# Reordering the input-norm pipeline for tiles 9 to 16 inside the first projection chunks, across the load, Pool, Scalar and Vector queues

A Trainium2 kernel in raw Bass, reviewed for correctness before it was run.

## The reference

~~~python
import jax, jax.numpy as jnp
from jax import lax
import numpy as np
D_MODEL = 1024
BATCH = 1
SEQ = 2048
DEPTH = 2
DEC_BATCH = 1
DEC_SEQ = 64
PAST_LEN = 1024
CHUNK = 64
N_MIXERS = 2
E_A = D_MODEL
CONV_W = 31
CONV_STATE = CONV_W - 1
E_B = 2 * D_MODEL
H_B = 8
DH_B = E_B // H_B
SGU_CHUNK = 128
EPS = 1e-6
N_A = (DEPTH + 1) // 2
N_B = DEPTH // 2
kernel_name = "chunk_causal_conformer_gmlp_hybrid_step"
def rmsnorm(x, g):
    xf = x.astype(jnp.float32)
    y = xf * lax.rsqrt(jnp.mean(xf * xf, axis=-1, keepdims=True) + EPS)
    return (y * g.astype(jnp.float32)).astype(x.dtype)
def layernorm(x, g, b):
    xf = x.astype(jnp.float32)
    mu = jnp.mean(xf, axis=-1, keepdims=True)
    xc = xf - mu
    var = jnp.mean(xc * xc, axis=-1, keepdims=True)
    return (xc * lax.rsqrt(var + EPS) * g.astype(jnp.float32) + b.astype(jnp.float32)).astype(x.dtype)
def causal_dwconv(x_pad, w, b):
    out = lax.conv_general_dilated(
        x_pad, w[:, None, :].astype(x_pad.dtype), window_strides=(1,), padding='VALID',
        dimension_numbers=('NWC', 'WIO', 'NWC'), feature_group_count=x_pad.shape[-1])
    return out + b.astype(out.dtype)
def conv_mixer(h, hist, w_in, conv_w, conv_b, ln_g, ln_b, w_out):
    p = h @ w_in
    a, g_glu, z = jnp.split(p, 3, axis=-1)
    c = a * jax.nn.sigmoid(g_glu)
    c_pad = jnp.concatenate([hist.astype(c.dtype), c], axis=1)
    y = causal_dwconv(c_pad, conv_w, conv_b)
    y = jax.nn.silu(layernorm(y, ln_g, ln_b)) * jax.nn.silu(z)
    return y @ w_out, c_pad[:, -CONV_STATE:]
def block_causal_mask(n):
    cid = jnp.arange(n) // CHUNK
    return cid[None, :] <= cid[:, None]
def sgu_mixer(h, chunk_len, w_in, ln_g, ln_b, w_s, s_bias, w_out):
    B, T, _ = h.shape
    p = h @ w_in
    uv = jax.nn.gelu(p[..., :2 * E_B], approximate=False)
    z = p[..., 2 * E_B:]
    u, v = jnp.split(uv, 2, axis=-1)
    v = layernorm(v, ln_g, ln_b)
    nc = T // chunk_len
    u5 = u.reshape(B, nc, chunk_len, H_B, DH_B)
    v5 = v.reshape(B, nc, chunk_len, H_B, DH_B)
    ws = jnp.where(block_causal_mask(chunk_len)[None], w_s[:, :chunk_len, :chunk_len], 0).astype(v.dtype)
    mixed = jnp.einsum('gij,bcjgd->bcigd', ws, v5)
    mixed = mixed + jnp.transpose(s_bias[:, :chunk_len]).astype(v.dtype)[None, None, :, :, None]
    s = (u5 * mixed).reshape(B, T, E_B) * jax.nn.silu(z)
    return s @ w_out, v
def setup_inputs(seed: int = 0) -> dict:
    key = jax.random.key(seed)
    ks = jax.random.split(key, 20)
    f32 = jnp.float32
    n = jax.random.normal
    return {
        "x_prompt": n(ks[0], (BATCH, SEQ, D_MODEL), f32),
        "x_sample": n(ks[1], (DEC_BATCH, DEC_SEQ, D_MODEL), f32),
        "state_conv": n(ks[2], (N_A, DEC_BATCH, CONV_STATE, E_A), f32) * 0.5,
        "pre_norm_g": 1.0 + 0.02 * n(ks[3], (DEPTH, D_MODEL), f32),
        "post_norm_g": 1.0 + 0.02 * n(ks[4], (DEPTH, D_MODEL), f32),
        "a_w_in": n(ks[5], (N_A, D_MODEL, 3 * E_A), f32) * D_MODEL ** -0.5,
        "a_conv_w": n(ks[6], (N_A, CONV_W, E_A), f32) * CONV_W ** -0.5,
        "a_conv_b": 0.02 * n(ks[7], (N_A, E_A), f32),
        "a_ln_g": 1.0 + 0.02 * n(ks[8], (N_A, E_A), f32),
        "a_ln_b": 0.02 * n(ks[9], (N_A, E_A), f32),
        "a_w_out": n(ks[10], (N_A, E_A, D_MODEL), f32) * E_A ** -0.5,
        "b_w_in": n(ks[11], (N_B, D_MODEL, 3 * E_B), f32) * D_MODEL ** -0.5,
        "b_ln_g": 1.0 + 0.02 * n(ks[12], (N_B, E_B), f32),
        "b_ln_b": 0.02 * n(ks[13], (N_B, E_B), f32),
        "b_w_s": n(ks[14], (N_B, H_B, SGU_CHUNK, SGU_CHUNK), f32) * SGU_CHUNK ** -0.5,
        "b_s_bias": 1.0 + 0.02 * n(ks[15], (N_B, H_B, SGU_CHUNK), f32),
        "b_w_out": n(ks[16], (N_B, E_B, D_MODEL), f32) * E_B ** -0.5,
    }
def reference(x_prompt, x_sample, state_conv, pre_norm_g, post_norm_g,
              a_w_in, a_conv_w, a_conv_b, a_ln_g, a_ln_b, a_w_out,
              b_w_in, b_ln_g, b_ln_b, b_w_s, b_s_bias, b_w_out):
    xp, xs = x_prompt, x_sample
    conv_p, conv_s, v_s = [], [], []
    dec_len = xs.shape[1]
    for i in range(DEPTH):
        j = i // N_MIXERS
        hp = rmsnorm(xp, pre_norm_g[i])
        hs = rmsnorm(xs, pre_norm_g[i])
        if i % N_MIXERS == 0:
            zero_hist = jnp.zeros((xp.shape[0], CONV_STATE, E_A), xp.dtype)
            op, cp = conv_mixer(hp, zero_hist, a_w_in[j], a_conv_w[j], a_conv_b[j],
                                a_ln_g[j], a_ln_b[j], a_w_out[j])
            os_, cs = conv_mixer(hs, state_conv[j], a_w_in[j], a_conv_w[j], a_conv_b[j],
                                 a_ln_g[j], a_ln_b[j], a_w_out[j])
            conv_p.append(cp)
            conv_s.append(cs)
        else:
            op, _ = sgu_mixer(hp, SGU_CHUNK, b_w_in[j], b_ln_g[j], b_ln_b[j],
                              b_w_s[j], b_s_bias[j], b_w_out[j])
            os_, vs = sgu_mixer(hs, dec_len, b_w_in[j], b_ln_g[j], b_ln_b[j],
                                b_w_s[j], b_s_bias[j], b_w_out[j])
            v_s.append(vs)
        xp = xp + rmsnorm(op, post_norm_g[i])
        xs = xs + rmsnorm(os_, post_norm_g[i])
    new_conv_prompt = jnp.stack(conv_p)
    new_conv_sample = jnp.stack(conv_s)
    new_sgu_v_sample = jnp.stack(v_s)
    return (xp, xs, new_conv_prompt, new_conv_sample, new_sgu_v_sample)
_drawn_inputs = setup_inputs
def setup_inputs(seed=0):
    import zlib
    import numpy as np
    out = dict(_drawn_inputs(seed))
    spreads = {}
    factors = {'post_norm_g': 2.692,
     'a_ln_g': 2.868,
     'a_ln_b': 3.126,
     'b_ln_g': 2.904,
     'b_ln_b': 2.776,
     'b_s_bias': 6.014}
    for name, (base, spread) in spreads.items():
        noise = np.random.default_rng([zlib.crc32(name.encode()), seed]).standard_normal(out[name].shape)
        drawn = base * np.exp(spread * noise) if base else spread * noise
        out[name] = __import__('jax').numpy.asarray(drawn.astype(out[name].dtype))
    for name, factor in factors.items():
        out[name] = (out[name] * factor).astype(out[name].dtype)
    return out
~~~

## The kernel before

This version passed the check below.

Parts that the change does not touch are left out, as marked.

~~~python
from contextlib import ExitStack
import concourse.bass as bass
from concourse import mybir
P = 128
D = 1024
EA = 1024
EB = 2048
N_PROMPT, N_SAMPLE = 2048, 64
NT = N_PROMPT + N_SAMPLE
TAPS = 31
EVEN, ODD = 16, 15
HIST = TAPS - 1
GROUPS = 8
KD = D // P
KB = EB // P
JA = EA // P
NTILES = 17
PADDED = HIST + N_PROMPT + HIST + N_SAMPLE
EPS = 1e-6
ORG = (0, 1024)
WIDTH = (1024, 1088)
TILES = (range(0, 8), range(8, 17))
CHUNKS = (((0, 512), (512, 512)), ((0, 364), (364, 364), (728, 360)))
NCH = (2, 3)
UNITS_A = 3 * JA
BY_VECTOR = 9
CONV_W = (1024, 1024 + HIST + N_SAMPLE)
NBLK = 2 * JA
AT_EVEN, AT_ODD = 1, 1 + EVEN
AT_Y0 = AT_ODD + ODD
AT_OVER, AT_BOTH = AT_Y0 + 1, AT_Y0 + 2
STEPS = AT_BOTH + EVEN
VW = 512
NQ = EB // VW
TH = tuple(w // 2 for w in WIDTH)
NG = (1, 2)
GW = tuple(t // n for t, n in zip(TH, NG))
SUBS = tuple(KB * n for n in NG)
KH = KD // 2
LEFT = {"M1": "A11", "M2": "A12", "M3": "S4", "M4": "A22", "M5": "S1", "M6": "S2", "M7": "S3"}
RIGHT = {"M1": "B11", "M2": "B21", "M3": "B22", "M4": "T4", "M5": "T1", "M6": "T2", "M7": "T3"}
SLOTS = ("T3", "B11", "T2", "T1", "B21")
SPLITS = (slice(0, 2), slice(2, 5), "B22", "T4")
SUMS = ("T3", "T2", "T1", "T4")
K_ORDER = (tuple(range(KB)), (5, 0, 1, 2, 3, 4, 6, 7) + tuple(range(8, KB)))
EARLY = 14
AHEAD = (4, 5)
P_CONVB, P_LNG, P_LNB, P_BG, P_BB = 0, 8, 16, 24, 40
NPAR = 56
# ... lines 50 to 68 left out
def build(nc, x, wa_in, wa_out, wb_v, wb_uz, wb_out, hist, conv_w, chan_par, pre_g, post_g, b_gb, ws_t, s_bias,
# ... lines 70 to 72 left out
    ALU = mybir.AluOpType
    ACT = mybir.ActivationFunctionType
    c_d = nc.dram_tensor("c_scratch", [JA, P, PADDED], fp32).ap()
    y_d = nc.dram_tensor("y_scratch", [NTILES, P, KD, P], fp32).ap()
    zs_d = nc.dram_tensor("silu_z_scratch", [NTILES, P, KD, P], fp32).ap()
    x1_d = nc.dram_tensor("x1_scratch", [NT, D], fp32).ap()
    v_d = nc.dram_tensor("v_scratch", [NT, EB], fp32).ap()
    s_d = nc.dram_tensor("s_scratch", [NTILES, P, KB, P], fp32).ap()
    ctx = ExitStack()
    with ctx:
# ... lines 83 to 95 left out
        def sem(name):
            return ctx.enter_context(nc.semaphore(name))
# ... lines 98 to 176 left out
        e_at = r.at
        cs = r("cs", [P, WIDTH[1]])
        zc = r("zc", [P, WIDTH[1]])
        unread = [Region(r2_at + KD * WIDTH[1] * 4 + 4 * D * i, c_at)(f"unread{i}", [P, D]) for i in range(8)]
# ... lines 181 to 219 left out
        QW = at(w_at, "QW", [P, len(SLOTS), 2, KH * P], f32r)
# ... lines 221 to 249 left out
        SR = [{"S1": [(all_k, at(r1_at + 8192, "S1r0", [P, KH, TH[0]])[:, :, :])],
# ... lines 251 to 272 left out
        PS = ctx.enter_context(nc.psum_tensor("PS", [P, 8, 512], fp32))
# ... lines 274 to 282 left out
        a_lot = [sem(f"a_lot{i}") for i in range(3)]
        a_hi, a_lo, a_mm, a_sig, a_prod, a_zs = (sem(f"a_{n}") for n in ("hi", "lo", "mm", "sig", "prod", "zs"))
        a_cst, a_zst, a_tap, a_conv = (sem(f"a_{n}") for n in ("cst", "zst", "tap", "conv"))
        a_cld, a_yst = sem("a_cld"), sem("a_yst")
# ... lines 287 to 326 left out
        def y_slot(t):
            return (t - TILES[half_of(t)][0]) % 3
        def unit_a(n):
            return n // UNITS_A, n % UNITS_A // 3, n % 3
        a_pos, a_free, count = {}, [], {"sig": 0, "prod": 0, "zs": 0}
        a_order = [(n, c) for c in range(2) for n in range(3)]
        a_order += [(n, c) for n in range(3, 2 * UNITS_A) for c in range(NCH[n // UNITS_A])]
        for n, c in a_order:
            kind = ("sig", "prod", "zs")[n % 3]
            count[kind] += 1
            a_pos[n, c] = len(a_free)
            a_free.append((kind, count[kind]))
        def a_end(n):
            return a_pos[n, NCH[n // UNITS_A] - 1] + 1
        def a_turned(n):
            return BY_VECTOR + 2 * (n - BY_VECTOR + 1)
        a_done = {"sig": a_sig, "prod": a_prod, "zs": a_zs}
        A_BANKS = 6
        def a_count(n, c):
            return a_free[a_pos[n, c]][1]
        def c_stored(b):
            return 16 * min(b + 1, JA) + 32 * max(b + 1 - JA, 0)
# ... lines 349 to 354 left out
        MIX = 6
# ... lines 356 to 393 left out
        def q_cols(h, part, sub):
            c0 = TH[h] * part + GW[h] * (sub % NG[h])
            return slice(c0, c0 + GW[h])
        ADDED = [[("S1a", 0), ("S1b", 0), ("S1c", 0), ("S2a", 0), ("S2b", 0)]
                 + [(f"S3{c}", i) for c in "abc" for i in range(len(SR[h]["S3"]))]
                 + [(f"S4{c}", 0) for c in "abc"] for h in range(2)]
        SPLIT = [[("S2", 0), ("S1", 0), ("S3", 0), ("S4", 0)],
# ... lines 401 to 414 left out
        V_TILES = tuple(NQ * len(TILES[h]) for h in range(2))
        V_DONE = (V_TILES[0], V_TILES[0] + V_TILES[1])
# ... lines 417 to 425 left out
        def tiled(dram, h, j):
            full = dram[TILES[h][0]:TILES[h][0] + 8, :, j, :].rearrange("t p n -> p t n")
            return full, dram[NTILES - 1, :, j, 0:N_SAMPLE]
        def oi(t):
            return t if t < 8 else t + 8
        def bi(t):
            return t + 8 if t < 8 else t + NTILES
        def x_loads(slot):
            return sum(1 for t in range(NTILES) if x_slot(t) == slot)
        S7_SLOTS = (0, 2, 1, 2, 0, 1, 0, 1) + (0, 2, 1) * 3
        def in_parts(t):
# ... lines 437 to 455 left out
        def _(sp):
            def x_load(t):
                if t >= 6:
                    sp.wait_ge(n1_sc, x_before(t) + 1)
                sp.dma_start(xt[x_slot(t)][0:rows(t), :], rows_of(x, t)).then_inc(n1_ld[x_slot(t)], 16)
            def a_load(n):
                if n >= 3:
                    sp.wait_ge(a_mm, a_end(n - 3))
                sp.dma_start(kp(raw[n % 3]), wa_in[n % UNITS_A, :, :]).then_inc(a_raw[n % 3], 16)
            def c_load(b):
# ... lines 466 to 478 left out
            def wo_load(h, k):
                if k == 0 and h == 0:
                    sp.wait_ge(a_mm, a_end(UNITS_A - 1))
                if h == 1:
                    sp.wait_ge(b_left, k + 1)
                sp.dma_start(rawo[:, k, :], wa_out[k * P:(k + 1) * P, :]).then_inc(w_raw[k], 16)
            def o_load_y(t):
                h = half_of(t)
                if t == TILES[h][0]:
                    sp.wait_ge(a_yst, c_stored(JA * (h + 1) - 1))
                    if h == 0:
                        sp.wait_ge(n1_tr, NTILES)
                if t >= TILES[h][0] + 3:
                    sp.wait_ge(o_sz, t - 2)
                sp.dma_start(ob[h].yb[y_slot(t)][:, :, 0:rows(t)], y_d[t, :, :, 0:rows(t)])\
                    .then_inc(o_ldy[y_slot(t)], 16)
            def o_load_z(t):
# ... lines 496 to 498 left out
                if t == 1:
                    sp.wait_ge(a_mm, a_end(2 * UNITS_A - 1))
                if t == 9:
                    sp.wait_ge(u_mix, KB)
# ... lines 503 to 511 left out
            def o_loads(h):
# ... lines 513 to 515 left out
                if h == 0:
                    sp.wait_ge(a_mm, a_end(2 * UNITS_A - 1))
                else:
                    sp.wait_ge(o_main, bi(7) + 1)
# ... lines 520 to 577 left out
            def vt_load(h, j):
                c0, first = slice(j * P, (j + 1) * P), TILES[h][0]
                if j == 0:
                    sp.wait_ge(v_bn, V_DONE[h])
                    for s, v in enumerate(v_stored(h)):
                        sp.wait_ge(v_st[s], v)
                else:
                    sp.wait_ge(u_mix, KB * h + j)
                    if h == 1:
                        sp.wait_ge(u_vo, j)
                sp.dma_start(vt[:, 0:8, :], v_d[first * P:(first + 8) * P, c0].rearrange("(t p) c -> p t c", p=P))\
                    .then_inc(u_ldv, 16)
                if h == 1:
                    sp.dma_start(vt[0:N_SAMPLE, 8, :], v_d[N_PROMPT:NT, c0]).then_inc(u_ldv, 16)
                    for i in range(2):
                        sp.dma_start(gb[:, i, :], b_gb[i:i + 1, c0].to_broadcast([N_SAMPLE, P])).then_inc(u_gb, 16)
            def wb_load(h, i):
                k, last = K_ORDER[h][i], SUBS[h] - 1
# ... lines 596 to 647 left out
            def b_stage(h):
# ... lines 649 to 654 left out
                for i in range(KB):
                    if i not in AHEAD:
                        wb_load(h, i)
                    if h == 0 and i == 3:
# ... lines 659 to 678 left out
                    for k in range(KD):
                        wo_load(1, k)
                else:
                    t = NTILES - 1
                    sp.wait_ge(o_post, bi(t) + 1)
                    sp.dma_start(rows_of(y_out, t), x7[t % 2][0:rows(t), :]).then_inc(b_end, 16)
                    sp.wait_ge(b_end, 16)
            x_load(0)
            sp.dma_start(con[:, :], consts).then_inc(ld_con, 16)
            sp.dma_start(gpre[0:1, :], pre_g[0:1, :]).then_inc(n1_g, 16)
            for t in range(1, 3):
                x_load(t)
            a_load(0)
            for t in range(3, 5):
                x_load(t)
            a_load(1)
            x_load(5)
            a_load(2)
            for t in range(6, 8):
                x_load(t)
            sp.dma_start(par[:, :], chan_par).then_inc(ld_par, 16)
            sp.dma_start(c_d[:, :, HIST + N_PROMPT:2 * HIST + N_PROMPT], hist).then_inc(ld_hist, 16)
            for t in range(8, 11):
                x_load(t)
            sp.wait_ge(n1_sc, 6)
            sp.dma_start(cw[:, :, :], conv_w).then_inc(ld_cw, 16)
            for n in range(2 * UNITS_A):
                if n + 3 < 2 * UNITS_A:
                    a_load(n + 3)
                if n == 2:
                    c_load(0)
                for i in (2 * n, 2 * n + 1):
                    if 11 + i < NTILES:
                        x_load(11 + i)
                c_loads(("A", n))
                if 25 <= n < 25 + KD:
                    wo_load(0, n - 25)
                if n == 41:
                    o_load_y(0)
                    o_load_z(0)
                    o_load_y(1)
                    o_load_y(2)
            o_loads(0)
            v_stage(0)
            q_stage(0)
            b_stage(0)
            o_loads(1)
            v_stage(1)
            q_stage(1)
            b_stage(1)
        @block.gpsimd
        def _(pool):
            def rsqrt(src, dst, n, added, done, count):
                nc.gpsimd.tensor_scalar(src[0:n], src[0:n], EPS, None, ALU.add).then_inc(added, 1)
                pool.wait_ge(added, count)
                nc.gpsimd.tensor_tensor(dst[0:n], src[0:n], half_neg[0:n, 0:1], ALU.pow).then_inc(done, 1)
            def a_low(n):
                pool.wait_ge(a_hi, n + 1)
                pool.wait_ge(a_lo, n)
                nc.gpsimd.tensor_tensor(kp(Wl[n % 3]), kp(raw[n % 3]), kp(Wh[n % 3]).bitcast(fp32), ALU.subtract)\
                    .then_inc(a_lo, 1)
            def a_low_added(n):
                pool.wait_ge(a_hi, a_turned(n))
                nc.gpsimd.dma_start(kp(Wl[n % 3]), wa_in[n % UNITS_A, :, :], accum_op=ALU.add).then_inc(a_lot[n % 3], 16)
            def n1_rsqrt(t):
                pool.wait_ge(n1_sq, t + 1)
                s = slice(t, t + 1)
                rsqrt(ss1[:, s], rn1[:, s], rows(t), n1_eps, n1_r, t + 1)
            def c_store(b):
                h, j = b // JA, b % JA
                pool.wait_ge(a_prod, a_count(UNITS_A * h + 3 * j + 1, NCH[h] - 1))
                c0 = HIST + ORG[h]
                nc.gpsimd.dma_start(c_d[j, :, c0:c0 + 1024], cs[:, 0:1024]).then_inc(a_cst, 16)
                if h == 1:
                    nc.gpsimd.dma_start(c_d[j, :, PADDED - N_SAMPLE:PADDED], cs[:, 1024:1088]).then_inc(a_cst, 16)
            def z_store(b):
                h, j = b // JA, b % JA
                pool.wait_ge(a_zs, a_count(UNITS_A * h + 3 * j + 2, NCH[h] - 1))
                full, tail = tiled(zs_d, h, j)
                nc.gpsimd.dma_start(full, zc[:, 0:1024].rearrange("p (t n) -> p t n", n=P)).then_inc(a_zst, 16)
# ... lines 759 to 840 left out
                nc.gpsimd.tensor_scalar(ss7[0:n, s], ss7[0:n, s], EPS, None, ALU.add).then_inc(o_eps2, 1)
                pool.wait_ge(o_eps2, bi(t) + 1)
                pool.wait_ge(o_sq, bi(t) + 2)
                nc.gpsimd.tensor_tensor(ss7[0:n, s], ss7[0:n, s], ss_end[0:n, :], ALU.add).then_inc(o_eps2, 1)
                pool.wait_ge(o_eps2, bi(t) + 2)
                nc.gpsimd.tensor_tensor(r27[0:n, s], ss7[0:n, s], half_neg[0:n, 0:1], ALU.pow).then_inc(o_r2, 1)
            def b_stage(h):
                for i, t in enumerate(TILES[h]):
                    pool.wait_ge(o_sq, bi(t) + 1)
                    if t == NTILES - 1:
                        b_end_rsqrt(t)
                        continue
                    rsqrt(ss7[:, t % 2:t % 2 + 1], r27[:, t % 2:t % 2 + 1], rows(t), o_eps2, o_r2, bi(t) + 1)
                    pool.wait_ge(o_post, bi(t) + 1)
                    nc.gpsimd.dma_start(rows_of(y_out, t), x7[t % 2][0:rows(t), :]).then_inc(b_st[t % 2], 16)
                    if h == 0:
                        if i in (5, 6):
                            ln_rsqrt(i + 3)
            nc.gpsimd.memset(ones_row[:, :], 1.0).then_inc(c_neg, 1)
            nc.gpsimd.memset(half_neg[:, :], -0.5).then_inc(c_neg, 1)
            pool.wait_ge(c_neg, 2)
            for t in range(9):
                n1_rsqrt(t)
                if t in (5, 7):
                    a_low(t // 2 - 1)
            for n in range(2 * UNITS_A):
                h, j, m = unit_a(n)
                for i in (2 * n, 2 * n + 1):
                    if 9 + i < NTILES:
                        n1_rsqrt(9 + i)
                if BY_VECTOR <= n + 2 < 2 * UNITS_A:
                    a_low_added(n + 2)
                if m == 1:
                    c_store(JA * h + j)
                if m == 2:
                    z_store(JA * h + j)
                y_stores(("A", n))
                if n in (44, 45):
                    ln_rsqrt(n - 44)
            pool.wait_ge(a_cst, c_stored(NBLK - 1))
            nc.gpsimd.dma_start(conv_out[:, :, 0, :], c_d[:, :, N_PROMPT:N_PROMPT + HIST].rearrange("j p n -> p j n"))\
                .then_inc(out_conv, 16)
            nc.gpsimd.dma_start(conv_out[:, :, 1, :], c_d[:, :, PADDED - HIST:PADDED].rearrange("j p n -> p j n"))\
                .then_inc(out_conv, 16)
            for i in range(0, len(TILES[0]) + 1):
                o_step(0, i)
            v_stage(0)
            u_stage(0)
            b_stage(0)
            for i in range(0, len(TILES[1]) + 1):
                o_step(1, i)
            v_stage(1)
            u_stage(1)
            b_stage(1)
            pool.wait_ge(out_conv, 32)
            pool.wait_ge(u_vst, 16 * KB)
            for s in range(2):
                pool.wait_ge(b_st[s], 16 * len(range(s, NTILES - 1, 2)))
        @block.scalar
        def _(act):
            def square_mean(out, src, acc_out, done):
                nc.scalar.activation(out, src, ACT.Square, scale=D ** -0.5, accum_out=acc_out).then_inc(done, 1)
            def n1_square(t):
                act.wait_ge(n1_ld[x_slot(t)], 16 * x_use(t))
                if t >= 8:
                    act.wait_ge(n1_tr, t - 1)
                n = rows(t)
                out = unread[t] if t < 8 else xn[t % 2]
                square_mean(out[0:n, :], xt[x_slot(t)][0:n, :], ss1[0:n, t:t + 1], n1_sq)
            def n1_high(t):
                act.wait_ge(n1_tr, t + 1)
                b = 4 if t < 8 and t % 2 else 6
                src = banks(b).rearrange("p (k n) -> p k n", k=KD)[:, :, 0:rows(t)]
                nc.scalar.activation(in_half(HAh[half_of(t)], t), src, ACT.Copy).then_inc(n1_hi, 1)
            def a_high(n):
                act.wait_ge(a_raw[n % 3], 16 * (n // 3 + 1))
                nc.scalar.activation(kp(Wh[n % 3]), kp(raw[n % 3]), ACT.Copy).then_inc(a_hi, 1)
                if n >= BY_VECTOR:
                    act.wait_ge(a_hi, a_turned(n) - 1)
                    nc.scalar.activation(kp(Wl[n % 3]), kp(Wh[n % 3]).bitcast(fp32), ACT.Copy, scale=-1.0)\
                        .then_inc(a_hi, 1)
            def a_chunk(n, c):
                h, j, m = unit_a(n)
                c0, w = CHUNKS[h][c]
                p = a_pos[n, c]
                if m == 0:
                    act.wait_ge(a_mm, p + 1)
                    if c == 0 and n >= 3:
                        act.wait_ge(a_cst, c_stored(JA * h + j - 1))
                    nc.scalar.activation(cs[:, c0:c0 + w], PS[:, p % A_BANKS, 0:w], ACT.Sigmoid).then_inc(a_sig, 1)
                if m == 2:
                    act.wait_ge(a_mm, p + 1)
                    if c == 0 and n >= 3:
                        act.wait_ge(a_zst, c_stored(JA * h + j - 1))
                    nc.scalar.activation(zc[:, c0:c0 + w], PS[:, p % A_BANKS, 0:w], ACT.Silu).then_inc(a_zs, 1)
                if c == (1 if n < 3 else 0):
                    if 3 <= n + 2 < 2 * UNITS_A:
                        a_high(n + 2)
                    if 26 <= n < 26 + KD:
                        wo_high(0, n - 26)
                if 0 <= p - 2 < 9:
                    n1_high(6 + p)
                    if 7 + p < NTILES:
                        n1_square(7 + p)
            def wo_high(h, k):
                act.wait_ge(*wo_arrived(h, k))
                nc.scalar.activation(Woh[:, k, :], rawo[:, k, :], ACT.Copy).then_inc(wo_hi, 1)
            def o_silu(t):
                y = ob[half_of(t)].yb[y_slot(t)]
                act.wait_ge(o_nrm, t + 1)
                for k in range(KD):
                    b = y[:, k, 0:rows(t)]
                    last = nc.scalar.activation(b, b, ACT.Silu, scale=par[:, P_LNG + k:P_LNG + k + 1],
                                                bias=par[:, P_LNB + k:P_LNB + k + 1])
                last.then_inc(o_sil, 1)
            def o_square(t):
                h, n, s = half_of(t), rows(t), t % 2
                act.wait_ge(o_main, oi(t) + 1)
                if t >= TILES[h][0] + 2:
                    act.wait_ge(n2_tr, t - 1)
                if t == 0:
                    act.wait_ge(a_cst, c_stored(NBLK - 1))
                    act.wait_ge(a_zst, c_stored(NBLK - 1))
                square_mean(ob[h].xn[s][0:n, :], banks(2 * s)[0:n, :], ss3[0:n, s:s + 1], o_sq)
            def n2_square(t):
                h, n, s = half_of(t), rows(t), t % 2
                act.wait_ge(o_post, oi(t) + 1)
                square_mean(ob[h].xn[s][0:n, :], ob[h].x1[s][0:n, :], ss2[0:n, s:s + 1], n2_sq)
            def o_high(t):
                o, n, s = ob[half_of(t)], rows(t), t % 2
                act.wait_ge(o_sz, t + 1)
# ... lines 972 to 1056 left out
            def s_high(h, n, parts=None):
                if (h, n) not in ((0, "S2"), (1, "S2"), (0, "S1")):
                    act.wait_ge(v_mm, V_DONE[h])
                step = {"S1": "S2b", "S2": "S2b", "S3": "S3c", "S4": "S4c"}[n]
# ... lines 1061 to 1209 left out
            def b_stage(h):
# ... lines 1211 to 1216 left out
                for i in range(n):
                    t = first + i
                    if t == NTILES - 1:
                        b_end_squares(t)
                    else:
# ... lines 1222 to 1233 left out
            for t in range(3):
                n1_square(t)
            a_high(0)
            for t in range(8):
                n1_high(t)
                if t + 3 < 9:
                    n1_square(t + 3)
                if t in (2, 4):
                    a_high(t // 2)
# ... lines 1243 to 1266 left out
        def _(dve):
            def split_low(out, full, hi, done):
                nc.vector.tensor_tensor(out, full, hi.bitcast(fp32), ALU.subtract).then_inc(done, 1)
            def n1_scale(t):
                n, s = rows(t), t % 2
                dve.wait_ge(n1_r, t + 1)
# ... lines 1273 to 1276 left out
                nc.vector.scalar_tensor_tensor(out=xn[s][0:n, :], in0=xt[x_slot(t)][0:n, :], scalar=rn1[0:n, t:t + 1],
                                               in1=factors[0:n, :], op0=ALU.mult, op1=ALU.mult).then_inc(n1_sc, 1)
            def n1_low(t):
                dve.wait_ge(n1_hi, t + 1)
                b = 4 if t < 8 and t % 2 else 6
# ... lines 1282 to 1292 left out
            def conv_step(b, k):
# ... lines 1294 to 1298 left out
                def filtered(out, first, src, w, start):
                    if start:
                        return nc.vector.tensor_scalar(out, src, w, None, ALU.mult)
                    return nc.vector.scalar_tensor_tensor(out=out, in0=src, scalar=w, in1=first, op0=ALU.mult, op1=ALU.add)
                if k == 0:
                    if b >= 1:
# ... lines 1305 to 1308 left out
                    dve.wait_ge(a_tap, (STEPS - 1) * b + k)
                if AT_EVEN <= k < AT_ODD:
                    i = k - AT_EVEN
                    ins = filtered(q0, q0, taken(2 * i, m + 1), cw[:, j, 2 * i:2 * i + 1], i == 0)
                if AT_ODD <= k < AT_Y0:
                    i = k - AT_ODD
                    ins = filtered(q1, q1, taken(2 * i + 1, m), cw[:, j, 2 * i + 1:2 * i + 2], i == 0)
                if k == AT_Y0:
                    if b >= 1:
                        dve.wait_ge(a_yst, c_stored(b - 1))
                    ins = nc.vector.scalar_tensor_tensor(out=yc[:, 0:2 * m:2], in0=acc[:, 0:m], scalar=bias, in1=q1,
                                                         op0=ALU.add, op1=ALU.add)
                if k == AT_OVER:
                    ins = nc.vector.scalar_tensor_tensor(out=over[:, 0:m], in0=acc[:, 1:m + 1], scalar=bias, in1=q1,
                                                         op0=ALU.subtract, op1=ALU.add)
                if k >= AT_BOTH:
                    i = k - AT_BOTH
                    w = cg[:, j, i:i + 1] if i < ODD else cw[:, j, TAPS - 1:TAPS]
                    out = over[:, 0:m] if i < ODD else yc[:, 1:2 * m:2]
                    ins = nc.vector.scalar_tensor_tensor(out=out, in0=pair[:, i:i + m], scalar=w, in1=over[:, 0:m],
                                                         op0=ALU.mult, op1=ALU.subtract if i == 0 else ALU.add)
                ins.then_inc(a_conv if k == STEPS - 1 else a_tap, 1)
            def conv_steps(k0, k1):
                for i in range(k0, k1):
                    conv_step(i // STEPS, i % STEPS)
            def fill(key):
                conv_steps(*steps_at.get(key, (0, 0)))
            def a_chunk(n, c):
                h, j, m = unit_a(n)
                c0, w = CHUNKS[h][c]
                p = a_pos[n, c]
                k0, k1 = steps_at.get(("A", n), (0, 0))
                conv_steps(k0 + (k1 - k0) * c // NCH[h], k0 + (k1 - k0) * (c + 1) // NCH[h])
                if c == (1 if n < 3 else 0):
                    if 3 <= n + 2 < BY_VECTOR:
                        a_low(n + 2)
                    if 26 <= n < 26 + KD:
                        wo_low(0, n - 26)
                if m == 1:
                    dve.wait_ge(a_sig, a_count(n - 1, c))
                    dve.wait_ge(a_mm, p + 1)
                    nc.vector.tensor_tensor(cs[:, c0:c0 + w], PS[:, p % A_BANKS, 0:w], cs[:, c0:c0 + w], ALU.mult)\
                        .then_inc(a_prod, 1)
                if 0 <= p - 2 < 9:
                    n1_low(6 + p)
                    if 7 + p < NTILES:
                        n1_scale(7 + p)
            def bc(ap, n):
                return ap.unsqueeze(1).to_broadcast([P, KD, n])
            def o_normal(t):
                n = rows(t)
                b = ob[half_of(t)].yb[y_slot(t)][:, :, 0:n]
                dve.wait_ge(o_bc, t + 1)
                nc.vector.tensor_tensor(b, b, bc(PS[:, 7, 0:n], n), ALU.mult).then_inc(o_nr, 1)
                dve.wait_ge(o_nr, t + 1)
                nc.vector.tensor_tensor(b, b, bc(PS[:, 7, n:2 * n], n), ALU.subtract).then_inc(o_nrm, 1)
            def o_stats(t, half):
                n = rows(t)
                dve.wait_ge(o_ytr, 2 * t + half + 1)
                nc.vector.bn_stats(bst[0:n, half, :], PS[0:n, 6, :]).then_inc(o_bn, 1)
                if half == 1:
                    dve.wait_ge(o_bn, 2 * t + 2)
                    nc.vector.bn_aggr(mv[0:n, t % 2, :], bst[0:n, :, :]).then_inc(o_agg, 1)
            def o_mean(t):
                n, s = rows(t), slice(t % 2, t % 2 + 1)
                dve.wait_ge(o_rs, t + 1)
                nc.vector.tensor_tensor(rm3[0:n, s], mv[0:n, t % 2, 0:1], rs3[0:n, s], ALU.mult).then_inc(o_rm, 1)
            def o_gain(t):
                h, n, s = half_of(t), rows(t), t % 2
                if t == TILES[h][0]:
                    dve.wait_ge(o_g, 16 * (h + 1))
                dve.wait_ge(o_sq, oi(t) + 1)
                nc.vector.tensor_tensor(ob[h].t[0:n, :], banks(2 * s)[0:n, :], ob[h].gpost[0:n, :], ALU.mult)\
                    .then_inc(o_pm, 1)
            def o_post_norm(t):
# ... lines 1384 to 1387 left out
                nc.vector.scalar_tensor_tensor(out=o.x1[s][0:n, :], in0=o.t[0:n, :], scalar=r23[0:n, s:s + 1],
                                               in1=o.x1[s][0:n, :], op0=ALU.mult, op1=ALU.add).then_inc(o_post, 1)
            def o_gate(t):
                o, n, s = ob[half_of(t)], rows(t), t % 2
                dve.wait_ge(o_sil, t + 1)
                dve.wait_ge(o_ldz[s], 16 * (t // 2 + 1))
                b = o.zb[s][:, :, 0:n]
                nc.vector.tensor_tensor(b, o.yb[y_slot(t)][:, :, 0:n], b, ALU.mult).then_inc(o_sz, 1)
            def n2_scale(t):
                h, n, s = half_of(t), rows(t), t % 2
# ... lines 1398 to 1401 left out
                nc.vector.scalar_tensor_tensor(out=o.xn[s][0:n, :], in0=o.x1[s][0:n, :], scalar=rn2[0:n, s:s + 1],
                                               in1=o.gpre[0:n, :], op0=ALU.mult, op1=ALU.mult).then_inc(n2_sc, 1)
            def o_low(t):
                o, n, s = ob[half_of(t)], rows(t), t % 2
# ... lines 1406 to 1475 left out
            def v_norm(j):
# ... lines 1477 to 1484 left out
                for n, ts, of, k in parts:
                    b = vt[0:n, ts, :]
                    nc.vector.tensor_tensor(b, b, vrs[0:n, of].unsqueeze(2).to_broadcast([n, k, P]), ALU.mult)\
                        .then_inc(u_vn, 1)
                dve.wait_ge(u_vn, KB + 2 * (j + 1))
                dve.wait_ge(u_gb, 32 * (j + 1))
                if j >= 1:
                    dve.wait_ge(u_vst, 16 * j)
                nc.vector.tensor_tensor(vo[:, :], vt[0:N_SAMPLE, 8, :], gb[:, 0, :], ALU.mult).then_inc(u_vom, 1)
                dve.wait_ge(u_vom, j + 1)
                nc.vector.tensor_tensor(vo[:, :], vo[:, :], gb[:, 1, :], ALU.add).then_inc(u_vo, 1)
# ... lines 1496 to 1500 left out
            def u_add_bias(h, j):
# ... lines 1502 to 1506 left out
                nc.vector.scalar_tensor_tensor(out=addj[:, :], in0=rsb[:, j // 2, :],
                                               scalar=par[:, P_BB + j:P_BB + j + 1], in1=sbb[:, j // 2, :],
                                               op0=ALU.mult, op1=ALU.add).then_inc(u_add, 1)
            def u_mixed(h, j):
                dve.wait_ge(u_add, KB * h + j + 1)
# ... lines 1512 to 1515 left out
                if h == 1:
                    nc.vector.scalar_tensor_tensor(out=m6[:, 1024:1088], in0=PS[:, 5, 0:N_SAMPLE], scalar=g1,
                                                   in1=addj[:, 0:N_SAMPLE], op0=ALU.mult, op1=ALU.add)
                nc.vector.scalar_tensor_tensor(
                    out=m6[:, 0:1024].rearrange("p (a n) -> p a n", n=P),
                    in0=banks(b).rearrange("p (a n) -> p a n", n=P), scalar=g1,
                    in1=addj[:, :].unsqueeze(1).to_broadcast([P, 8, P]), op0=ALU.mult, op1=ALU.add).then_inc(u_mev, 1)
            def q_add_up(h, b, j):
                if b == "T3":
# ... lines 1525 to 1650 left out
            def q_gate_u(h, part, j):
                c = slice(part * TH[h], (part + 1) * TH[h])
                dve.wait_ge(u_gel, q_gel(h, ("C11", "C21")[part], q_last(h, j)))
                dve.wait_ge(u_mev, KB * h + j + 1)
                nc.vector.tensor_tensor(m6[:, c], m6[:, c], gu[h][:, c], ALU.mult).then_inc(u_mu, 1)
            def q_gate_z(h, j):
                dve.wait_ge(u_silu, q_silu(h, "C12", q_last(h, j)))
                dve.wait_ge(u_mu, q_gated(h, 1, j))
                c = slice(0, WIDTH[h])
                nc.vector.tensor_tensor(m6[:, c], m6[:, c], sz[:, c], ALU.mult).then_inc(u_mz, 1)
            def q_stage(h):
                first, last = TILES[h][0], SUBS[h] - 1
                s_low(h, "S3")
                if h == 0:
                    dve.wait_ge(v_rs, 1)
                    nc.vector.scalar_tensor_tensor(out=vneg[:, :], in0=vmv[:, 0:8, 0], scalar=-1.0, in1=vrs[:, 0:8],
                                                   op0=ALU.mult, op1=ALU.mult).then_inc(v_neg, 1)
                if h == 1:
                    s_low(h, "S1")
# ... lines 1670 to 1740 left out
            def b_gain(t):
                n = rows(t)
                if t > 0:
                    dve.wait_ge(o_post, bi(t))
                dve.wait_ge(o_sq, bi(t) + (2 if t == NTILES - 1 else 1))
                nc.vector.tensor_tensor(t7[0:n, :], banks(b_pair(t))[0:n, :], gpb[0:n, :], ALU.mult).then_inc(o_pm, 1)
            def b_post_norm(t):
                n, s = rows(t), t % 2
# ... lines 1749 to 1751 left out
                nc.vector.scalar_tensor_tensor(out=x7[s][0:n, :], in0=t7[0:n, :], scalar=r27[0:n, s:s + 1],
                                               in1=x7[s][0:n, :], op0=ALU.mult, op1=ALU.add).then_inc(o_post, 1)
            def b_stage(h):
                first, n = TILES[h][0], len(TILES[h])
# ... lines 1756 to 1773 left out
            nc.vector.memset(vmv[:, :, :], 0.0).then_inc(v_zero, 1)
            n1_scale(0)
            n1_scale(1)
            a_low(0)
            for t in range(8):
                n1_low(t)
                if t + 2 < 9:
                    n1_scale(t + 2)
            for i, n in ((0, HIST), (CONV_W[0] + HIST, 2), (CONV_W[1] + HIST, 2)):
                nc.vector.memset(cp[:, i:i + n], 0.0).then_inc(c_pad, 1)
# ... lines 1784 to 1802 left out
        def _(pe):
# ... lines 1804 to 1829 left out
            def a_chunk(n, c):
                h, s = n // UNITS_A, n % 3
                c0, w = CHUNKS[h][c]
                p = a_pos[n, c]
                if c == 0:
                    if n < BY_VECTOR:
                        pe.wait_ge(a_lo, n + 1)
                    else:
                        pe.wait_ge(a_lot[n % 3], 16 * ((n - BY_VECTOR) // 3 + 1))
                if p >= A_BANKS:
                    kind, v = a_free[p - A_BANKS]
                    pe.wait_ge(a_done[kind], v)
                if n == 0 and c == 1:
# ... lines 1843 to 1845 left out
                if n == UNITS_A and c == 0:
                    pe.wait_ge(n1_lo, NTILES)
                if (n, c) == (0, 0):
                    last = a_first_chunk()
                else:
                    for k in range(KD):
                        last = three(PS[:, p % A_BANKS, 0:w], Wh[s][:, k, :], Wl[s][:, k, :], HAh[h][:, k, c0:c0 + w],
                                     HAl[h][:, k, c0:c0 + w], k == 0, k == KD - 1)
                last.then_inc(a_mm, 1)
                if 0 <= p - 2 < 9:
                    n1_transpose(6 + p)
            def o_transpose(t, half):
# ... lines 1858 to 1860 left out
                if t == 0 and half == 0:
                    pe.wait_ge(n1_lo, NTILES)
                if t == 8 and half == 0:
                    pe.wait_ge(u_mev, KB)
# ... lines 1865 to 1878 left out
            def n2_transpose(t):
# ... lines 1880 to 1882 left out
                if t == 0:
                    pe.wait_ge(a_zs, a_count(2 * UNITS_A - 1, 2))
                if t == 8:
                    pe.wait_ge(o_pm, bi(5) + 1)
# ... lines 1887 to 1890 left out
            def o_ready(t):
# ... lines 1892 to 1900 left out
                else:
                    for p in (120 - A_BANKS + 2 * i, 121 - A_BANKS + 2 * i):
                        kind, v = a_free[p]
                        pe.wait_ge(a_done[kind], v)
# ... lines 1905 to 2156 left out
def kernel(x_prompt, x_sample, state_conv, pre_norm_g, post_norm_g, a_w_in, a_conv_w, a_conv_b, a_ln_g, a_ln_b,
# ... lines 2158 to 2191 left out
    for name, a in ins.items():
        a = np.ascontiguousarray(a)
        arrays[f"{name}_in"] = a
        args[name] = nc.dram_tensor(f"{name}_in", a.shape, mybir.dt.from_np(a.dtype), kind="ExternalInput").ap()
    for name, shape in outs.items():
        args[name] = nc.dram_tensor(f"{name}_dram", shape, mybir.dt.float32, kind="ExternalOutput").ap()
# ... lines 2198 to 2204 left out
~~~

## The change

The norm of the second half's input tiles is interleaved with the first chunks of the first projection. The change starts the square and scale of the next tile at the head of each chunk and puts the gate product and the high and low evacuations before the weight splits and convolution steps. The tensor engine should then find its next transpose input ready sooner. Input loads and reciprocal roots are redistributed over the early units to match the new order.

~~~diff
--- before.py
+++ after.py
@@ -702,15 +702,14 @@
                 x_load(t)
             sp.wait_ge(n1_sc, 6)
             sp.dma_start(cw[:, :, :], conv_w).then_inc(ld_cw, 16)
             for n in range(2 * UNITS_A):
+                for t in ((11, 12), (13,), (14,), (15, 16))[n] if n < 4 else ():
+                    x_load(t)
                 if n + 3 < 2 * UNITS_A:
                     a_load(n + 3)
                 if n == 2:
                     c_load(0)
-                for i in (2 * n, 2 * n + 1):
-                    if 11 + i < NTILES:
-                        x_load(11 + i)
                 c_loads(("A", n))
                 if 25 <= n < 25 + KD:
                     wo_load(0, n - 25)
                 if n == 41:
@@ -864,11 +863,10 @@
                 if t in (5, 7):
                     a_low(t // 2 - 1)
             for n in range(2 * UNITS_A):
                 h, j, m = unit_a(n)
-                for i in (2 * n, 2 * n + 1):
-                    if 9 + i < NTILES:
-                        n1_rsqrt(9 + i)
+                for t in ((9, 10), (11,), (12,), (13, 14, 15), (16,))[n] if n < 5 else ():
+                    n1_rsqrt(t)
                 if BY_VECTOR <= n + 2 < 2 * UNITS_A:
                     a_low_added(n + 2)
                 if m == 1:
                     c_store(JA * h + j)
@@ -922,8 +920,10 @@
             def a_chunk(n, c):
                 h, j, m = unit_a(n)
                 c0, w = CHUNKS[h][c]
                 p = a_pos[n, c]
+                if 0 <= p - 2 < 9 and 7 + p < NTILES:
+                    n1_square(7 + p)
                 if m == 0:
                     act.wait_ge(a_mm, p + 1)
                     if c == 0 and n >= 3:
                         act.wait_ge(a_cst, c_stored(JA * h + j - 1))
@@ -932,17 +932,15 @@
                     act.wait_ge(a_mm, p + 1)
                     if c == 0 and n >= 3:
                         act.wait_ge(a_zst, c_stored(JA * h + j - 1))
                     nc.scalar.activation(zc[:, c0:c0 + w], PS[:, p % A_BANKS, 0:w], ACT.Silu).then_inc(a_zs, 1)
+                if 0 <= p - 2 < 9:
+                    n1_high(6 + p)
                 if c == (1 if n < 3 else 0):
                     if 3 <= n + 2 < 2 * UNITS_A:
                         a_high(n + 2)
                     if 26 <= n < 26 + KD:
                         wo_high(0, n - 26)
-                if 0 <= p - 2 < 9:
-                    n1_high(6 + p)
-                    if 7 + p < NTILES:
-                        n1_square(7 + p)
             def wo_high(h, k):
                 act.wait_ge(*wo_arrived(h, k))
                 nc.scalar.activation(Woh[:, k, :], rawo[:, k, :], ACT.Copy).then_inc(wo_hi, 1)
             def o_silu(t):
@@ -1332,28 +1330,35 @@
                 for i in range(k0, k1):
                     conv_step(i // STEPS, i % STEPS)
             def fill(key):
                 conv_steps(*steps_at.get(key, (0, 0)))
+            def a_product(n, c):
+                h, j, m = unit_a(n)
+                c0, w = CHUNKS[h][c]
+                p = a_pos[n, c]
+                if m == 1:
+                    dve.wait_ge(a_sig, a_count(n - 1, c))
+                    dve.wait_ge(a_mm, p + 1)
+                    nc.vector.tensor_tensor(cs[:, c0:c0 + w], PS[:, p % A_BANKS, 0:w], cs[:, c0:c0 + w], ALU.mult)\
+                        .then_inc(a_prod, 1)
             def a_chunk(n, c):
                 h, j, m = unit_a(n)
                 c0, w = CHUNKS[h][c]
                 p = a_pos[n, c]
+                if 0 <= p - 2 < 9:
+                    if 7 + p < NTILES:
+                        n1_scale(7 + p)
+                    a_product(n, c)
+                    n1_low(6 + p)
                 k0, k1 = steps_at.get(("A", n), (0, 0))
                 conv_steps(k0 + (k1 - k0) * c // NCH[h], k0 + (k1 - k0) * (c + 1) // NCH[h])
                 if c == (1 if n < 3 else 0):
                     if 3 <= n + 2 < BY_VECTOR:
                         a_low(n + 2)
                     if 26 <= n < 26 + KD:
                         wo_low(0, n - 26)
-                if m == 1:
-                    dve.wait_ge(a_sig, a_count(n - 1, c))
-                    dve.wait_ge(a_mm, p + 1)
-                    nc.vector.tensor_tensor(cs[:, c0:c0 + w], PS[:, p % A_BANKS, 0:w], cs[:, c0:c0 + w], ALU.mult)\
-                        .then_inc(a_prod, 1)
-                if 0 <= p - 2 < 9:
-                    n1_low(6 + p)
-                    if 7 + p < NTILES:
-                        n1_scale(7 + p)
+                if not 0 <= p - 2 < 9:
+                    a_product(n, c)
             def bc(ap, n):
                 return ap.unsqueeze(1).to_broadcast([P, KD, n])
             def o_normal(t):
                 n = rows(t)
~~~

## The check

The check is the build for the chip, then a run in the instruction-level simulator with its race detector on. The run must end, and the outputs must be finite and agree with the reference within bounds. The ways it can end:

A. it passes
B. a data race: two accesses to the same memory (SBUF, PSUM or DRAM) that nothing orders, a PSUM bank conflict among them
C. a semaphore race: a wait that different increments can meet, or an increment or clear that is not ordered with a wait and can change what the wait sees
D. deadlock or hang: instructions wait on each other for ever, whether the build finds the cycle, the simulator stops, or the run times out
E. NaN or inf turns up in an output or on the way
F. wrong values: finite, but they differ from the reference by more than the check allows
G. a read of memory that was never written or still holds another tile's data, or an access out of bounds
H. the build refuses the kernel: no space, an operand or instruction that the hardware rules do not allow, or a check of the builder such as low-precision accumulation
I. the chip stops the program with an error

## The review, before the run

The arithmetic, shapes and addresses are the same instructions as before. What can break is queue order: a cycle of waits, or an ordering that used to come for free.

**Positions.** `a_order` gives p=0..5 = (0,0),(1,0),(2,0),(0,1),(1,1),(2,1), then (3,0),(3,1),(4,0),(4,1),(5,0) at p=6..10. The window `0 <= p - 2 < 9` is p=2..10. It covers `n1_high`/`n1_low` for tiles 8..16 and square/scale for tiles 9..16. The new tuples load 11..16 and take roots 9..16, each once and in ascending order, so the counts in `n1_eps`, `n1_r` and `n1_sc` still match.

**Square before high (Scalar).** `n1_square(7+p)` waits `n1_tr >= 6+p`, so it needs tile 5+p transposed. The tensor engine does that after matmul p-1. That transpose needs `n1_scale(5+p)` from Vector chunk p-2 and, with banks 6-7 single-buffered, presumably `n1_low(4+p)`, also from chunk p-2. Nothing in chunk p is needed.

**Scale before low (Vector).** `n1_scale(7+p)` needs the root of the square above. `n1_low(6+p)` needs `n1_high(6+p)`, hence the transpose after matmul p, hence `n1_scale(6+p)` from chunk p-1. This continues the pre-loop pattern, where `n1_scale(t + 2)` follows `n1_low(t)`.

**Product moved.** In the window, m=1 occurs at p=4, 8 and 9. At p=4 it needs `a_sig` 2 (p=3) and `a_mm` 5. At p=8 and 9 it needs `a_sig` 3 and 4 (p=6, 7). None depends on the `n1_low` or convolution steps now placed after it. Outside the window, p=1 and p>=11, `if not 0 <= p - 2 < 9` runs it exactly once.

**Pool queue, the least trusted place.** Its order is roots 9, 10, 11; `c_store(0)`; 12; `z_store(0)`; 13, 14, 15; 16; `c_store(1)`.
- `c_store(0)` waits `a_prod` 2, the product at p=4, behind `n1_scale(11)`. Root 11 is ahead of the store.
- `z_store(0)` waits the second Silu at p=5, behind `n1_square(12)` on Scalar. That square needs `n1_tr` 11, from roots up to tile 10 and lows up to tile 9.
- `c_store(1)` waits the product at p=9, behind `n1_scale(16)`. Root 16 is issued earlier in the same trip n=4. Had it come after the store, the queues would lock.

**Sync queue.**
- `x_load(11)` and `x_load(12)` now precede `a_load(3)`. Even with only two slots they would need at most `n1_scale(10)`, in Vector chunk 3. `a_high(3)` needs the weights at p=4.
- `x_load(13)` precedes `a_load(4)`, and `x_load(14)` precedes `a_load(5)`; these weights are used at p=5 and p=6.
- `x_load(15)` and `x_load(16)` follow `c_load(0)`, which should need only the product at p=4, and precede `a_load(6)`, used at p=8. Their squares run at p=8 and p=9.

**Buffers.**
- `xn[t%2]`: the tensor engine's read of tile t-2 is closed by `n1_tr >= t-1`; the square's scratch write and the scale's write are ordered through `n1_sq` and `n1_r`.
- `xt`: reuse still waits `n1_sc`, which follows the square through the root.
- `cs`: sigmoid at p=6 waits `a_cst` 16. `zc`: Silu at p=10 waits `a_zst` 16.
- Banks 0-5: matmul p waits `a_done` for p-6, unchanged. Banks 6-7: Vector reads after `n1_hi`, so it does not meet Scalar there.
- `Wh`/`Wl`: `a_high` and `a_low` keep their order, so `a_hi` and `a_lo` counts hold.

**Residual doubt.** The bodies of `n1_transpose`, `c_load`, `c_loads`, `y_stores` and part of `n1_scale` are not shown. An entry for units 2 or 3 in `c_loads` or `y_stores` that waited on later work could stall tiles 15 or 16. A convolution block has 50 steps and its first load is issued at n=2, so such an early entry is unlikely. The `factors` operand stays ordered behind Scalar's pre-loop work through `n1_sq` and `n1_r`.

A 88%, B 3%, C 1%, D 6%, E 0.5%, F 0.5%, G 0.5%, H 0.4%, I 0.1%.

Forecast: A

## The result

The version passed the check.

## An earlier try

An earlier version of this change failed with a data race:

~~~text
RaceCondition: Single-core race (core 0)
READ(Wl0_111) without proper synchronization with prior op WRITE(raw0_112) that updates a_raw0 to 32, but this READ only waited on a_raw0 >= 16. The prior op is SDMA packets on HWDGE queue of SP (qSPDynamicHW) engines 0,1,2,3,4,5,6,7,8,9,10,11,12,13,14,15 (#15 on engine 0).
Prior Instruction I-255 :  SP DMACopy wait:S[a_lo]>=1 out=[dt.float32@raw0_112_set:[[1024, 128], [1, 1024]]] in=[dt.float32@wa_in_in_set+393216:[[1024, 128], [1, 1024]]] queue=qSPDynamicHW mode=Copy oob_is_err=True cce_op=AluOpType.bypass single_packet=False ant_dge_precooked=True  update:S[a_raw0]+=16
Current Instruction I-9768 :  PE Matmult out=[dt.float32@PS_set:[[4096, 128], [1, 256]]] in=[dt.float32r@HAh0_70_set:[[8192, 128], [1, 256]], dt.float32r@Wl0_111_set:[[1024, 128], [1, 128]]] start_tensor_calc=False stop_tensor_calc=False tile_size=(128, 128) tile_position=(0, 0) 
~~~

From that version to this one:

~~~diff
--- before.py
+++ after.py
@@ -453,21 +453,19 @@
             return 16 * KB + 32 * KB * h
         block = ctx.enter_context(nc.Block())
         @block.sync
         def _(sp):
             def x_load(t):
                 if t >= 6:
                     sp.wait_ge(n1_sc, x_before(t) + 1)
                 sp.dma_start(xt[x_slot(t)][0:rows(t), :], rows_of(x, t)).then_inc(n1_ld[x_slot(t)], 16)
             def a_load(n):
-                if 3 <= n < BY_VECTOR:
-                    sp.wait_ge(a_lo, n - 2)
-                elif n >= BY_VECTOR:
+                if n >= 3:
                     sp.wait_ge(a_mm, a_end(n - 3))
                 sp.dma_start(kp(raw[n % 3]), wa_in[n % UNITS_A, :, :]).then_inc(a_raw[n % 3], 16)
             def c_load(b):
                 h, j = b // JA, b % JA
                 sp.wait_ge(a_cst, c_stored(b))
                 if b >= 1:
                     sp.wait_ge(a_tap, (STEPS - 1) * (b - 1) + AT_Y0)
                 if h == 0:
                     sp.dma_start(cp[:, HIST:HIST + 1024], c_d[j, :, HIST:HIST + 1024]).then_inc(a_cld, 16)
@@ -695,31 +693,28 @@
                 x_load(t)
             a_load(1)
             x_load(5)
             a_load(2)
             for t in range(6, 8):
                 x_load(t)
             sp.dma_start(par[:, :], chan_par).then_inc(ld_par, 16)
             sp.dma_start(c_d[:, :, HIST + N_PROMPT:2 * HIST + N_PROMPT], hist).then_inc(ld_hist, 16)
             for t in range(8, 11):
-                a_load(t - 5)
                 x_load(t)
+            sp.wait_ge(n1_sc, 6)
             sp.dma_start(cw[:, :, :], conv_w).then_inc(ld_cw, 16)
             for n in range(2 * UNITS_A):
-                if BY_VECTOR <= n + 3 < 2 * UNITS_A:
+                for t in ((11, 12), (13,), (14,), (15, 16))[n] if n < 4 else ():
+                    x_load(t)
+                if n + 3 < 2 * UNITS_A:
                     a_load(n + 3)
                 if n == 2:
                     c_load(0)
-                for i in (2 * n, 2 * n + 1):
-                    if 11 + i < NTILES:
-                        x_load(11 + i)
-                if n + 6 < BY_VECTOR:
-                    a_load(n + 6)
                 c_loads(("A", n))
                 if 25 <= n < 25 + KD:
                     wo_load(0, n - 25)
                 if n == 41:
                     o_load_y(0)
                     o_load_z(0)
                     o_load_y(1)
                     o_load_y(2)
             o_loads(0)
@@ -863,21 +858,20 @@
             nc.gpsimd.memset(ones_row[:, :], 1.0).then_inc(c_neg, 1)
             nc.gpsimd.memset(half_neg[:, :], -0.5).then_inc(c_neg, 1)
             pool.wait_ge(c_neg, 2)
             for t in range(9):
                 n1_rsqrt(t)
                 if t in (5, 7):
                     a_low(t // 2 - 1)
             for n in range(2 * UNITS_A):
                 h, j, m = unit_a(n)
-                for i in (2 * n, 2 * n + 1):
-                    if 9 + i < NTILES:
-                        n1_rsqrt(9 + i)
+                for t in ((9, 10), (11,), (12,), (13, 14, 15), (16,))[n] if n < 5 else ():
+                    n1_rsqrt(t)
                 if BY_VECTOR <= n + 2 < 2 * UNITS_A:
                     a_low_added(n + 2)
                 if m == 1:
                     c_store(JA * h + j)
                 if m == 2:
                     z_store(JA * h + j)
                 y_stores(("A", n))
                 if n in (44, 45):
                     ln_rsqrt(n - 44)
@@ -921,37 +915,37 @@
                 nc.scalar.activation(kp(Wh[n % 3]), kp(raw[n % 3]), ACT.Copy).then_inc(a_hi, 1)
                 if n >= BY_VECTOR:
                     act.wait_ge(a_hi, a_turned(n) - 1)
                     nc.scalar.activation(kp(Wl[n % 3]), kp(Wh[n % 3]).bitcast(fp32), ACT.Copy, scale=-1.0)\
                         .then_inc(a_hi, 1)
             def a_chunk(n, c):
                 h, j, m = unit_a(n)
                 c0, w = CHUNKS[h][c]
                 p = a_pos[n, c]
+                if 0 <= p - 2 < 9 and 7 + p < NTILES:
+                    n1_square(7 + p)
                 if m == 0:
                     act.wait_ge(a_mm, p + 1)
                     if c == 0 and n >= 3:
                         act.wait_ge(a_cst, c_stored(JA * h + j - 1))
                     nc.scalar.activation(cs[:, c0:c0 + w], PS[:, p % A_BANKS, 0:w], ACT.Sigmoid).then_inc(a_sig, 1)
                 if m == 2:
                     act.wait_ge(a_mm, p + 1)
                     if c == 0 and n >= 3:
                         act.wait_ge(a_zst, c_stored(JA * h + j - 1))
                     nc.scalar.activation(zc[:, c0:c0 + w], PS[:, p % A_BANKS, 0:w], ACT.Silu).then_inc(a_zs, 1)
+                if 0 <= p - 2 < 9:
+                    n1_high(6 + p)
                 if c == (1 if n < 3 else 0):
                     if 3 <= n + 2 < 2 * UNITS_A:
                         a_high(n + 2)
                     if 26 <= n < 26 + KD:
                         wo_high(0, n - 26)
-                if 0 <= p - 2 < 9:
-                    n1_high(6 + p)
-                    if 7 + p < NTILES:
-                        n1_square(7 + p)
             def wo_high(h, k):
                 act.wait_ge(*wo_arrived(h, k))
                 nc.scalar.activation(Woh[:, k, :], rawo[:, k, :], ACT.Copy).then_inc(wo_hi, 1)
             def o_silu(t):
                 y = ob[half_of(t)].yb[y_slot(t)]
                 act.wait_ge(o_nrm, t + 1)
                 for k in range(KD):
                     b = y[:, k, 0:rows(t)]
                     last = nc.scalar.activation(b, b, ACT.Silu, scale=par[:, P_LNG + k:P_LNG + k + 1],
@@ -1331,38 +1325,45 @@
                     out = over[:, 0:m] if i < ODD else yc[:, 1:2 * m:2]
                     ins = nc.vector.scalar_tensor_tensor(out=out, in0=pair[:, i:i + m], scalar=w, in1=over[:, 0:m],
                                                          op0=ALU.mult, op1=ALU.subtract if i == 0 else ALU.add)
                 ins.then_inc(a_conv if k == STEPS - 1 else a_tap, 1)
             def conv_steps(k0, k1):
                 for i in range(k0, k1):
                     conv_step(i // STEPS, i % STEPS)
             def fill(key):
                 conv_steps(*steps_at.get(key, (0, 0)))
+            def a_product(n, c):
+                h, j, m = unit_a(n)
+                c0, w = CHUNKS[h][c]
+                p = a_pos[n, c]
+                if m == 1:
+                    dve.wait_ge(a_sig, a_count(n - 1, c))
+                    dve.wait_ge(a_mm, p + 1)
+                    nc.vector.tensor_tensor(cs[:, c0:c0 + w], PS[:, p % A_BANKS, 0:w], cs[:, c0:c0 + w], ALU.mult)\
+                        .then_inc(a_prod, 1)
             def a_chunk(n, c):
                 h, j, m = unit_a(n)
                 c0, w = CHUNKS[h][c]
                 p = a_pos[n, c]
+                if 0 <= p - 2 < 9:
+                    if 7 + p < NTILES:
+                        n1_scale(7 + p)
+                    a_product(n, c)
+                    n1_low(6 + p)
                 k0, k1 = steps_at.get(("A", n), (0, 0))
                 conv_steps(k0 + (k1 - k0) * c // NCH[h], k0 + (k1 - k0) * (c + 1) // NCH[h])
                 if c == (1 if n < 3 else 0):
                     if 3 <= n + 2 < BY_VECTOR:
                         a_low(n + 2)
                     if 26 <= n < 26 + KD:
                         wo_low(0, n - 26)
-                if m == 1:
-                    dve.wait_ge(a_sig, a_count(n - 1, c))
-                    dve.wait_ge(a_mm, p + 1)
-                    nc.vector.tensor_tensor(cs[:, c0:c0 + w], PS[:, p % A_BANKS, 0:w], cs[:, c0:c0 + w], ALU.mult)\
-                        .then_inc(a_prod, 1)
-                if 0 <= p - 2 < 9:
-                    n1_low(6 + p)
-                    if 7 + p < NTILES:
-                        n1_scale(7 + p)
+                if not 0 <= p - 2 < 9:
+                    a_product(n, c)
             def bc(ap, n):
                 return ap.unsqueeze(1).to_broadcast([P, KD, n])
             def o_normal(t):
                 n = rows(t)
                 b = ob[half_of(t)].yb[y_slot(t)][:, :, 0:n]
                 dve.wait_ge(o_bc, t + 1)
                 nc.vector.tensor_tensor(b, b, bc(PS[:, 7, 0:n], n), ALU.mult).then_inc(o_nr, 1)
                 dve.wait_ge(o_nr, t + 1)
                 nc.vector.tensor_tensor(b, b, bc(PS[:, 7, n:2 * n], n), ALU.subtract).then_inc(o_nrm, 1)
~~~

## Which parts matter

Each of these was run through the same check:

- the change without its part at lines 706 to 706 (from `if n + 3 < 2 * UNITS_A:`) of the kernel before: deadlocked ("DeadlockException: Deadlock detected! / simulate(): machine quiescent with 7 timeline(s) still parked — deadlock: /   core 0 I-10009: parked on SemWait { wait: SyncWait { sync_type: semaphore, id: 116, ant_name: Some("n1_sc"), wait_mode: sem_ge_imm, wait_value: Some(12), wait_reg: None }, receive_overhead_ns: 12 }")
- the change without its part at lines 1340 to 1355 (from `k0, k1 = steps_at.get(("A", n), (0, 0))`) of the kernel before: passed the check

## Why

The change reorders existing instructions over four queues, so the main risk is a cycle of waits. Chunks are counted by position p as in `a_order`: unit 1 ends at p=4, unit 2 at p=5, and unit 4 takes p=8 and 9.

**Product behind the scale.** Vector now runs `n1_scale(7 + p)` before `a_product(n, c)` for p=2..9. At p=9 the order is scale 16, then the second product of unit 4. On Pool, `n1_rsqrt(16)` stands in trip n=4 ahead of `c_store(1)`, which waits for that product. Root 16 therefore never sits behind a store that needs it. With 16 moved to trip 5, Pool would wait in the store for a product that stands behind scale 16, which waits for root 16: a deadlock (not run). Root 11 in trip 1, ahead of `c_store(0)`, is the same case at p=4.

**Sync.** `c_load(0)` in trip 2 waits for `c_store(0)`, hence for the product at p=4, hence for scale 11. `x_load(11)` is issued in trip 0, so the chain ends. Placed after `c_load(0)`, it would close a cycle (not run).

**Scratch in `xn`.** Scalar now squares tile 7+p before `n1_high(6 + p)`. Before, that high part had already waited for `n1_tr` 7+p, more than the square needs. Now the square's own `act.wait_ge(n1_tr, t - 1)` asks for 6+p. `n1_high(5 + p)`, in the chunk before or, at p=2, ahead of the loop, has already waited for the same count on Scalar. So the square still does not write `xn[t % 2]` while tile t-2 is being transposed. The scale into the same slot follows through `n1_sq`, the root and `dve.wait_ge(n1_r, t + 1)`. For these tiles the earlier high part would cover that transpose's read even if the square's own bound were t-2 (not run).

**Weight buffers.** The earlier try decides this place. For units 3 to 8 its `a_load` waited only for `a_lo`, n-2. The reported write reads `wa_in` at 393216 = 3 × 128 × 1024, so it is unit 3, with `wait:S[a_lo]>=1`. The reported read of `Wl0` had seen only `a_raw0` at 16, the first load of that slot. The report treats `raw0` and `Wl0` as shared memory; their placement is in lines left out. `a_lo` shows the low part computed, not read by the tensor engine. Here `sp.wait_ge(a_mm, a_end(n - 3))` waits for the last matmul of the slot's previous unit. That line is also in the kernel before. The try had the old Pool, Scalar and Vector orders, so it tests nothing of the new ones.

**The runs with a part left out.** Without the insertion at line 706, the old `x_load` loop is still gone and tiles 11 to 16 are never loaded. In code order, Scalar's `n1_square(11)` stands at the head of p=4, Pool's root 11 in trip 1, and Vector's `n1_scale(11)` at p=4. Each waits for the one before, and the square waits for the missing load. `n1_sc` stops at 11, and the printed waiter needs 12. That waiter is probably the transpose of tile 11 after matmul 5; the message names no engine. This run shows the loads are needed, not that their order is.

Restoring Vector's old `a_chunk` body also passed. Vector's new order is therefore not needed for the check, and the other queues' new orders work with either one.

**Not settled.** The Scalar and Pool parts were not left out singly. The bodies of `n1_transpose`, `x_before`, `c_loads` and `y_stores` are not visible, and no run shows timing.

## On a chip

Nothing shown says whether the tensor engine finds its transposes sooner on a chip, since the runs report only correctness. The Trainium skill's page "VectorE: DVE Perf Modes" warns of a trn2 bug in which high-rate semaphore increments from one engine can deadlock another, and advises spacing dense completion increments from several engines. Whether this kernel's increments are dense enough, and whether the simulator models that bug, is not shown.

## The review in hindsight

The forecast was right. The deciding step was numbering the chunks and placing every root against the store next to it: "Root 16 is issued earlier in the same trip n=4. Had it come after the store, the queues would lock." The same walk over the sync queue put `x_load(11)` ahead of `a_load(3)` and found `x_load(15)` and `x_load(16)` behind `c_load(0)`.

There is one omission, harmless here because the line concerned is unchanged. For the weight buffers the review says only that "`a_high` and `a_low` keep their order, so `a_hi` and `a_lo` counts hold". That checks counts, not the refill of `raw[n % 3]` while the slot is still in use, which is where the earlier try raced. The line that closes it, `sp.wait_ge(a_mm, a_end(n - 3))`, was visible and could have been quoted.

A smaller one: the review opens by asking for "an ordering that used to come for free". It quotes `n1_tr >= t-1` but does not say that `n1_high(6 + p)` used to run first with a stronger wait, nor that `n1_high(5 + p)` in the chunk before still covers this one.

## What to carry to other kernels

When work moves within in-order queues, number the trips. For each wait on another queue, check that what it needs is issued ahead of anything there that waits back. When an instruction moves ahead of one with a stronger wait, check that its own wait, with those still ahead of it in its queue, is enough.

A buffer may be refilled only after its last reader has finished. The earlier try waited for the low part to be computed instead of consumed, and raced with the tensor engine's read.
